# A change to a kernel

A Trainium2 kernel in raw Bass. Each change is traced through the code before it is run; then its result is given, and at the end why.

## The inputs

From the reference program:

~~~python
D_MODEL = 1024
BATCH = 1
SEQ = 1024
DEPTH = 1
N_META = 16
LEAD = 128
N_PAD = LEAD - N_META
BLOCK = 128
HG_HEADS = 8
HG_DK = 128
HG_DV = 128
HG_WIDTH = HG_HEADS * HG_DK
HG_CHUNK = 16
MLA_HEADS = 16
MLA_NOPE = 128
MLA_ROPE = 64
MLA_V = 128
MLA_Q_RANK = 384
MLA_KV_RANK = 256
MLA_SCALE = (MLA_NOPE + MLA_ROPE) ** -0.5
ROPE_BASE = 10000.0
PEER_HEADS = 8
PEER_NKEYS = 128
PEER_N = PEER_NKEYS * PEER_NKEYS
PEER_HALF = 128
PEER_QDIM = 2 * PEER_HALF
PEER_TOPK = 16
ALPHA = (2 * DEPTH) ** 0.25
BETA = (8 * DEPTH) ** -0.25
EPS = 1e-5
IN_SIZES = (HG_WIDTH, HG_WIDTH, HG_WIDTH, HG_WIDTH, MLA_Q_RANK, MLA_KV_RANK, MLA_ROPE, D_MODEL, D_MODEL)
IN_WIDTH = 4 * HG_WIDTH + MLA_Q_RANK + MLA_KV_RANK + MLA_ROPE + 2 * D_MODEL
kernel_name = 'hybrid_hgrn2_mla_peer_block'
_drawn_inputs = setup_inputs
def setup_inputs(seed: int = 0) -> dict:
    key = jax.random.key(seed)
    ks = jax.random.split(key, 20)
    nrm = jax.random.normal
    f32 = jnp.float32
    L = DEPTH
    return {
        'x': nrm(ks[0], (BATCH, SEQ, D_MODEL), f32),
        'meta_tokens': nrm(ks[1], (N_META, D_MODEL), f32),
        'hgrn_lb_logits': 0.1 * nrm(ks[2], (DEPTH + 1, HG_WIDTH), f32),
        'w_in': nrm(ks[3], (L, D_MODEL, IN_WIDTH), f32) * D_MODEL ** -0.5,
        'q_norm_gain': 1.0 + 0.01 * nrm(ks[4], (L, MLA_Q_RANK), f32),
        'kv_norm_gain': 1.0 + 0.01 * nrm(ks[5], (L, MLA_KV_RANK), f32),
        'w_uq': nrm(ks[6], (L, MLA_Q_RANK, MLA_HEADS * (MLA_NOPE + MLA_ROPE)), f32) * MLA_Q_RANK ** -0.5,
        'w_ukv': nrm(ks[7], (L, MLA_KV_RANK, MLA_HEADS * (MLA_NOPE + MLA_V)), f32) * MLA_KV_RANK ** -0.5,
        'hgrn_norm_gain': 1.0 + 0.01 * nrm(ks[8], (L, HG_WIDTH), f32),
        'w_proj_hgrn': nrm(ks[9], (L, HG_WIDTH, D_MODEL), f32) * HG_WIDTH ** -0.5,
        'w_proj_mla': nrm(ks[10], (L, MLA_HEADS * MLA_V, D_MODEL), f32) * (MLA_HEADS * MLA_V) ** -0.5,
        'w_out': nrm(ks[11], (L, D_MODEL, D_MODEL), f32) * (BETA * D_MODEL ** -0.5),
        'ln1_gain': 1.0 + 0.01 * nrm(ks[12], (L, D_MODEL), f32),
        'ln1_bias': 0.01 * nrm(ks[13], (L, D_MODEL), f32),
        'peer_query': nrm(ks[14], (L, D_MODEL, PEER_HEADS * PEER_QDIM), f32) * D_MODEL ** -0.5,
        'peer_sub_keys': nrm(ks[15], (L, PEER_HEADS, 2, PEER_NKEYS, PEER_HALF), f32) * PEER_HALF ** -0.5,
        'peer_u': nrm(ks[16], (L, PEER_N, D_MODEL), f32) * D_MODEL ** -0.5,
        'peer_v': nrm(ks[17], (L, PEER_N, D_MODEL), f32) * BETA,
        'ln2_gain': 1.0 + 0.01 * nrm(ks[18], (L, D_MODEL), f32),
        'ln2_bias': 0.01 * nrm(ks[19], (L, D_MODEL), f32),
    }
def setup_inputs(seed=0):
    import zlib
    import numpy as np
    out = dict(_drawn_inputs(seed))
    spreads = {}
    factors = {'q_norm_gain': 8.0,
     'kv_norm_gain': 8.0,
     'hgrn_norm_gain': 20.788,
     'ln2_gain': 33.629,
     'ln2_bias': 33.009}
    for name, (base, spread) in spreads.items():
        noise = np.random.default_rng([zlib.crc32(name.encode()), seed]).standard_normal(out[name].shape)
        drawn = base * np.exp(spread * noise) if base else spread * noise
        out[name] = jnp.asarray(drawn.astype(out[name].dtype))
    for name, factor in factors.items():
        out[name] = (out[name] * factor).astype(out[name].dtype)
    return out
~~~

## The kernel

This version passes the check below. Parts that the changes do not touch are left out, as marked.

~~~python
from contextlib import ExitStack
import numpy as np
import concourse.bass as bass
from concourse import mybir
F32 = mybir.dt.float32
U32 = mybir.dt.uint32
U8 = mybir.dt.uint8
ALU = mybir.AluOpType
ACT = mybir.ActivationFunctionType
AX = mybir.AxisListType.X
P = 128
D = 1024
KD = D // P
SEQ = 1024
META = 16
HALF = 256
NH = SEQ // HALF
NB = HALF // P
NBLK = SEQ // P
KEYS = META + SEQ
CHUNK = 16
PAIR = 2 * CHUNK
NPAIR = HALF // PAIR
HG = 8
MH = 16
QT, KVT = 3, 2
ROPE = 64
SCALE = float((128 + ROPE) ** -0.5)
PH = 8
TOP = 16
NSEL = PH * TOP
ALPHA = float(2 ** 0.25)
EPS = 1e-5
NEG = -1e30
DVC = 10 + NB
STEPS = 4
ROUNDS = NSEL // STEPS
GSLOT = STEPS * NB
GELU_A, GELU_B = 0.044715, 0.7978845608028654
C_ID, C_ONE, C_MA, C_NS, C_END = 0, P, 2 * P, 2 * P + HALF, 2 * P + 2 * HALF
C_CAUS = C_END + HALF
C_IOTA = C_CAUS + P
C_COS = C_IOTA + 32
C_SIN = C_COS + KEYS
C_W = C_SIN + KEYS
ARENA_W = 42400
def constants():
# ... lines 48 to 52 left out
    tl = t % P
    c[:, C_MA:C_MA + HALF] = (s[:, None] <= tl) & (s[:, None] // CHUNK == tl // CHUNK)
    c[:, C_NS:C_NS + HALF] = t % CHUNK != 0
    c[:, C_END:C_END + HALF] = t % CHUNK == CHUNK - 1
    c[:, C_CAUS:C_CAUS + P] = np.where(s[None, :] <= s[:, None], 0.0, NEG)
    c[:, C_IOTA:C_IOTA + 32] = np.arange(32) % 16
    inv = (np.float32(10000.0) ** (-np.arange(32, dtype=np.float32) / np.float32(32))).astype(np.float32)
    ang = np.arange(KEYS, dtype=np.float32)[None, :] * inv[:, None]
    c[:, C_COS:C_COS + KEYS] = np.tile(np.cos(ang), (4, 1))
    c[:, C_SIN:C_SIN + KEYS] = np.concatenate([-np.sin(ang), np.sin(ang)] * 2)
    cross = (s[:, None] // PAIR == tl // PAIR) & (s[:, None] // CHUNK % 2 == 0) & (tl // CHUNK % 2 == 1)
    return c, cross.astype(np.float32)
def build_program(nc, a):
    with ExitStack() as ctx:
        def sb(name, shape, dt=F32, where=ctx):
            return where.enter_context(nc.sbuf_tensor(name, shape, dt))
# ... lines 69 to 76 left out
        sem = {n: ctx.enter_context(nc.semaphore("s_" + n)) for n in names}
        got = [ctx.enter_context(nc.semaphore(f"s_got{i}")) for i in range(GSLOT)]
        stage_done = ctx.enter_context(nc.semaphore("s_stage_done"))
        def end_stage(eng, n):
            eng.drain().then_inc(stage_done, 1)
            eng.wait_ge(stage_done, 5 * n + 5)
        def apart(eng):
            eng.sem_inc(sem["apart"], 1)
        PS = ctx.enter_context(nc.psum_tensor("PS", [P, 8 * 512], F32))
        def bank(i):
            return PS[:, 512 * i:512 * i + HALF]
        def wide(i):
            return PS[:, 512 * i:512 * i + 512]
        C = sb("C", [P, C_W])
        MB = sb("MB", [P, HALF], U8)
        PV = sb("PV", [P, 29])
        small = sb("small", [P, 64])
        fcol = small[:, 56:59]
        LB, OML = small[:, 0:8], small[:, 8:16]
        EPSC = small[:, 16:17]
# ... lines 97 to 99 left out
        EIDX = sb("EIDX", [P, NB, NSEL], U32)
        GATE = sb("GATE", [P, NB, NSEL])
        XM = sb("XM", [P, KD, META])
        ident, ones = C[:, C_ID:C_ID + P], C[:, C_ONE:C_ONE + P]
        ARENA = sb("ARENA", [P, ARENA_W])
        top = [0]
        def at(off):
            top[0] = off
        def new(n):
            v = ARENA[:, top[0]:top[0] + n]
            top[0] += n
            assert top[0] <= ARENA_W
            return v
        def new3(x, y):
            return new(x * y).rearrange("p (x y) -> p x y", x=x)
        def new4(x, y, z):
            return new(x * y * z).rearrange("p (x y z) -> p x y z", x=x, y=y)
        at(0)
        ROW = [new(2 * D) for _ in range(GSLOT)]
        HB, ACC = new3(NB, D), new3(NB, D)
        IDX = [new(NB).bitcast(U32) for _ in range(STEPS)]
        ga_, gx_, gz_, gt_, gu_, gw_ = (new(GSLOT) for _ in range(6))
        st2 = new(16)
        BASE = top[0]
        XT = new3(KD, HALF)
        YH = new3(HG, HALF)
        YM = new3(MH, HALF)
# ... lines 127 to 151 left out
        V = new3(NBLK + 1, 2 * P)
        PR = [new(KEYS) for _ in range(2)]
# ... lines 154 to 156 left out
        MIX = new3(KD, HALF)
# ... lines 158 to 161 left out
        HT = new3(KD, HALF)
        XK = new3(NB, D)
# ... lines 164 to 166 left out
        WO = new3(KD, D)
# ... lines 168 to 188 left out
        def jobs_of(hf):
            nfull = NB * (hf + 1)
            out = [("qrA", None), ("qn", 0), ("qrB", None), ("qn", 1)]
            out += [("kn", (e, c, min(512, META + HALF * (hf + 1) - c)))
                    for c in range(0, META + HALF * (hf + 1), 512) for e in range(2)]
            out += [("v", (j, 2)) for j in range(0, nfull, 2)] + [("v", (nfull, 1))]
            return [(what, arg, 7 - i % 2, i // 2) for i, (what, arg) in enumerate(out)]
        def bank_jobs(hf, b):
            return sum(j[2] == b for j in jobs_of(hf))
        def before(count, hf, u):
            return count(hf) * u + 8 * sum(count(x) for x in range(hf))
        def groups_of(hf):
            out, n = [], 0
            for i in range(2 * NB):
                tiles = list(range(NB * hf + i % NB + 2))
                here = []
                for c in range(0, len(tiles), 4):
                    here.append((tiles[c:c + 4], 3 + n % 2, n // 2))
                    n += 1
                out.append(here)
            return out
        def bank_groups(hf, b):
            return sum(g[1] == b for here in groups_of(hf) for g in here)
        def keys_of(hf, b):
            return META + HALF * hf + P * (b + 1)
        def rows_of(hf, b, tile):
            return P if tile < NB * hf + b + 1 else META
        def cols(b):
            return slice(P * b, P * b + P)
# ... lines 218 to 275 left out
        def _(pe):
            def mm(out, lhsT, rhs, start, stop):
                return pe.matmul(out, lhsT, rhs, start=start, stop=stop, skip_group_check=True)
            def product(out, w, x, n=KD):
                for kt in range(n):
                    last = mm(out, w(kt), x(kt), kt == 0, kt == n - 1)
                return last
# ... lines 283 to 302 left out
            for hf in range(NH):
                def project(g, name):
# ... lines 305 to 310 left out
                    for i in range(NB if name == "I" else 1):
                        for kt in range(KD):
                            if name == "I":
                                last = mm(bank(b)[:, cols(i)], XT[:, kt, cols(i)], w[:, kt, :], kt == 0, kt == KD - 1)
                            else:
                                last = mm(bank(b), w[:, kt, :], XT[:, kt, :], kt == 0, kt == KD - 1)
                            if kt == KD - 1 and i == (NB if name == "I" else 1) - 1:
                                last.then_inc(sem[name], 1)
                            yield
                def all_of(steps):
                    for _ in steps:
                        pass
                def head(g, following):
                    pe.wait_ge(sem["ks32"], g + 1)
                    pe.wait_ge(sem["st"], g * NPAIR)
# ... lines 326 to 343 left out
                    more = iter(())
                    if following:
                        def both():
                            yield from project(g + 1, "F")
                            yield from project(g + 1, "G")
                        more = both()
                    pe.wait_ge(sem["qd32"], g + 1)
                    for p in range(NPAIR):
# ... lines 352 to 356 left out
                        mm(u, ksT[r:r + 32, c:c + P], isb[r:r + 32, c:c + P], True, True).then_inc(sem["St"], 1)
                        next(more, None)
                        next(more, None)
                        if p == 0:
                            pe.wait_ge(sem["S0"], g + 1)
                        else:
                            pe.wait_ge(sem["st"], g * NPAIR + p)
                        mm(bank(6)[:, 32 * p:32 * p + 32], Spp[p % 2], qd32[:, 32 * p:32 * p + 32], False,
                           True).then_inc(sem["inter"], 1)
                    all_of(more)
                    if following:
                        all_of(project(g + 1, "Q"))
                    pe.wait_ge(sem["sq"], g + 1)
                    mm(bank(4), ones, sqh, True, True).then_inc(sem["ms"], 1)
                    if following:
                        all_of(project(g + 1, "I"))
                pe.wait_ge(sem["xt_in"], 16 * hf + 16)
                for name in "FGQI":
                    all_of(project(HG * hf, name))
                with pe.Fori(0, HG - 1) as h:
                    head(h + HG * hf, True)
# ... lines 378 to 399 left out
                def pair(u):
                    G = u + 8 * hf
# ... lines 402 to 423 left out
                    def scores(i):
                        e, b = divmod(i, NB)
                        nk = keys_of(hf, b)
                        pe.wait_ge(sem["exp"], G * 2 * NB + i)
                        for c in range(0, nk, 512):
                            n = min(512, nk - c)
                            mm(PS[:, c:c + n], qn[e][:, cols(b)], kn[e][:, c:c + n], True, False)
                            last = mm(PS[:, c:c + n], qr[ROPE * e:ROPE * e + ROPE, cols(b)],
                                      krT[ROPE * e:ROPE * e + ROPE, c:c + n], False, True)
                        last.then_inc(sem["Sm"], 1)
                    def turn(i, group):
                        tiles, bk, n = group
                        pe.wait_ge(sem[f"pe{bk}"], before(lambda x: bank_groups(x, bk), hf, u) + n)
                        for s, t in enumerate(tiles):
                            r = rows_of(hf, i % NB, t)
                            last = pe.transpose(wide(bk)[0:r, cols(s)], PR[i % 2][:, P * t:P * t + r], ident)
                        last.then_inc(sem[f"pt{bk}"], 1)
                    def values(i, group):
                        e, b = divmod(i, NB)
                        tiles, bk, n = group
                        pe.wait_ge(sem[f"pe{bk}"], before(lambda x: bank_groups(x, bk), hf, u) + (n + 1))
                        for s, t in enumerate(tiles):
                            r = rows_of(hf, b, t)
                            last = mm(bank(5)[:, cols(b)], V[0:r, t, cols(e)], PTs[bk - 3][0:r, cols(s)],
                                      t == 0, r < P)
                        last.then_inc(sem[f"pv{bk}"], 1)
                    def output(i):
                        pe.wait_ge(sem["pn"], G * 2 * NB + (i + 1))
                        if i % NB == 0:
                            pe.wait_ge(sem["OE"], G * 2 + i // NB)
                        for n, group in enumerate(groups[i]):
                            turn(i, group)
                            if n:
                                values(i, groups[i][n - 1])
                        values(i, groups[i][-1])
# ... lines 459 to 466 left out
                with pe.Fori(0, KD) as n:
                    N = n + KD * hf
# ... lines 469 to 487 left out
                with pe.Fori(0, PH) as h:
                    H = h + PH * hf
# ... lines 490 to 496 left out
                        pe.wait_ge(sem["pqe"], H * 2 + (j + 1))
                        pe.wait_ge(sem["pse"], H * 2 + j)
                        for b in range(NB):
                            last = mm(bank(2 + j)[:, cols(b)], qT[j][:, cols(b)], wsk[:, j, :], True, True)
                        last.then_inc(sem["ps"], 1)
                end_stage(pe, 6 * hf + 5)
            end_stage(pe, 6 * NH)
        @block.scalar
        def _(act):
            def run(out, in_, func, done, **kw):
                return act.activation(out, in_, func, **kw).then_inc(sem[done], 1)
            def tanh(R, p):
                act.wait_ge(sem["g_z"], R * 2 * STEPS + (2 * p + 2))
                run(gt_[:, NB * p:NB * p + NB], gz_[:, NB * p:NB * p + NB], ACT.Tanh, "g_th", scale=GELU_B)
            def weigh(R, p):
                act.wait_ge(sem["g_w"], R * 2 * STEPS + (2 * p + 2))
                v = ROW[NB * p + 1][:, D:2 * D]
                run(v, v, ACT.Copy, "g_v", scale=gw_[:, NB * p + 1:NB * p + 2])
            def norm2(c):
                for b in range(NB):
                    n = NB * c + b
                    act.wait_ge(sem["q1"], 3 * n)
                    run(junk, ACC[:, b, :], ACT.Copy, "q1", accum_out=st2[:, 8 * b:8 * b + 1])
                    act.wait_ge(sem["q2"], n + 1)
                    act.wait_ge(sem["q1"], 3 * n + 1)
                    run(junk, ACC[:, b, :], ACT.Square, "q1", bias=st2[:, 8 * b + 1:8 * b + 2],
                        accum_out=st2[:, 8 * b + 2:8 * b + 3])
                    act.wait_ge(sem["q1"], 3 * n + 2)
                    run(st2[:, 8 * b + 3:8 * b + 4], st2[:, 8 * b + 2:8 * b + 3], ACT.Sqrt, "q1", scale=1.0 / D,
                        bias=EPSC)
            act.wait_ge(sem["lb_ready"], 3)
            run(small[:, 24:40], small[:, 24:40], ACT.Exp, "lb_ready")
            act.wait_ge(sem["m_F"], HG)
            run(msg, PS[:, 0:P], ACT.Sigmoid, "m_act")
            act.wait_ge(sem["m_I"], HG)
            run(miT[0:META, :], PS[0:META, 512:512 + HG * P], ACT.Copy, "m_act")
            act.wait_ge(sem["m_pe"], 1)
            run(mksT[0:META, :], PS[0:META, 1536:1536 + HG * P], ACT.Copy, "m_act")
            for hf in range(NH):
                def forget(g):
                    act.wait_ge(sem["F"], g + 1)
                    act.wait_ge(sem["f"], g * 2)
                    run(sg, bank(0), ACT.Sigmoid, "sig")
                def gate(g):
                    act.wait_ge(sem["G"], g + 1)
                    act.wait_ge(sem["t2"], g)
                    run(sg2, bank(1), ACT.Sigmoid, "sigG")
                def inputs(g):
                    act.wait_ge(sem["I"], g + 1)
                    act.wait_ge(sem["inter"], g * NPAIR)
                    run(isb, bank(3), ACT.Copy, "isb")
                def head(g, h, following):
                    act.wait_ge(sem["T"], g + 1)
                    act.wait_ge(sem["inter"], g * NPAIR)
                    run(ksT, bank(5), ACT.Copy, "ksT")
                    R = h + ROUNDS * (hf - 1)
                    for p in range(STEPS):
                        if hf:
                            tanh(R, p)
                            if p:
                                weigh(R, p - 1)
                        if following and p == 1:
                            forget(g + 1)
                    if following:
                        gate(g + 1)
                    if hf:
                        weigh(R, STEPS - 1)
                    act.wait_ge(sem["inter"], g * NPAIR + NPAIR)
                    act.wait_ge(sem["ms"], g)
                    run(sqh, bank(6), ACT.Square, "sq")
                    act.wait_ge(sem["ms"], g + 1)
                    act.wait_ge(sem["rs"], g)
                    run(std, bank(4), ACT.Sqrt, "std", scale=1.0 / P, bias=EPSC)
                    if following:
                        inputs(g + 1)
                forget(HG * hf)
                gate(HG * hf)
                inputs(HG * hf)
                with act.Fori(0, HG - 1) as h:
                    head(h + HG * hf, h, True)
                head(HG * hf + HG - 1, HG - 1, False)
                end_stage(act, 6 * hf)
                for i in range(QT + KVT):
                    act.wait_ge(sem["cj"], 7 * hf + i + 1)
                    run(csq[:, i, :], bank(i), ACT.Square, "csq")
                act.wait_ge(sem["mq"], hf + 1)
                run(cstd, bank(7), ACT.Sqrt, "stdq", scale=1.0 / (QT * P), bias=EPSC)
                act.wait_ge(sem["mkv"], hf + 1)
                act.wait_ge(sem["rsq"], hf + 1)
                run(cstd, bank(7), ACT.Sqrt, "stdkv", scale=1.0 / (KVT * P), bias=EPSC)
                if hf == 0:
                    act.wait_ge(sem["m_pe"], 3)
                    run(mcsq.rearrange("p a b -> p (a b)"), bank(7)[:, 0:KVT * META], ACT.Square, "m_act")
                    act.wait_ge(sem["m_pe"], 4)
                    run(mstd, bank(0)[:, 0:META], ACT.Sqrt, "m_act", scale=1.0 / (KVT * P), bias=EPSC)
                end_stage(act, 6 * hf + 1)
                groups = groups_of(hf)
                with act.Fori(0, 8) as u:
                    G = u + 8 * hf
                    for what, arg, b, n in jobs_of(hf):
                        if b == 7:
                            continue
                        act.wait_ge(sem["j6"], before(lambda x: bank_jobs(x, 6), hf, u) + (n + 1))
                        if what == "qn":
                            run(qn[arg], bank(6), ACT.Copy, "e6")
                        elif what == "kn":
                            e, c, n_ = arg
                            run(kn[e][:, c:c + n_], wide(6)[:, 0:n_], ACT.Copy, "e6")
                        else:
                            j, many = arg
                            r = P if many == 2 else META
                            run(V[0:r, j:j + many, :], wide(6)[0:r, 0:256 * many], ACT.Copy, "e6")
                        if hf and n < STEPS:
                            tanh(u * 2 + (ROUNDS * (hf - 1) + 8), n)
                            if n:
                                weigh(u * 2 + (ROUNDS * (hf - 1) + 8), n - 1)
                    if hf:
                        weigh(u * 2 + (ROUNDS * (hf - 1) + 8), STEPS - 1)
                    def copy_turned(i):
                        for tiles, bk, n in groups[i]:
                            if bk == 3:
                                act.wait_ge(sem["pt3"], before(lambda x: bank_groups(x, 3), hf, u) + (n + 1))
                                act.wait_ge(sem["pv3"], before(lambda x: bank_groups(x, 3), hf, u) + n)
                                full = [t for t in tiles if rows_of(hf, i % NB, t) == P]
                                if full:
                                    one = act.activation(PTs[0][:, 0:P * len(full)], wide(3)[:, 0:P * len(full)],
                                                         ACT.Copy)
                                if len(full) < len(tiles):
                                    s = len(full)
                                    one = act.activation(PTs[0][0:META, cols(s)], wide(3)[0:META, cols(s)], ACT.Copy)
                                one.then_inc(sem["pe3"], 1)
                        if i % NB == NB - 1:
                            act.wait_ge(sem[f"pv{bk}"], before(lambda x: bank_groups(x, bk), hf, u) + (n + 1))
                            run(YM[:, bass.ds(u * 2 + i // NB, 1), :], bank(5), ACT.Copy, "OE")
                    for i in range(2 * NB):
# ... lines 632 to 637 left out
                        if hf:
                            tanh(u * 2 + (ROUNDS * (hf - 1) + 9), i)
                            if i:
                                weigh(u * 2 + (ROUNDS * (hf - 1) + 9), i - 1)
                    copy_turned(2 * NB - 1)
                    if hf:
                        weigh(u * 2 + (ROUNDS * (hf - 1) + 9), STEPS - 1)
                end_stage(act, 6 * hf + 2)
                with act.Fori(0, KD) as n:
                    N = n + KD * hf
# ... lines 648 to 653 left out
                    if hf:
                        for p in range(STEPS):
                            tanh(n + (ROUNDS * (hf - 1) + 24), p)
                            if p:
                                weigh(n + (ROUNDS * (hf - 1) + 24), p - 1)
                        weigh(n + (ROUNDS * (hf - 1) + 24), STEPS - 1)
                end_stage(act, 6 * hf + 3)
                if hf:
# ... lines 662 to 681 left out
                def queries_and_scores(H):
                    for j in range(2):
                        act.wait_ge(sem["pq"], H * 2 + (j + 1))
                        act.wait_ge(sem["ps"], H * 2 + j)
                        run(qT[j], bank(j), ACT.Copy, "pqe")
                    for j in range(2):
                        act.wait_ge(sem["ps"], H * 2 + (j + 1))
                        act.wait_ge(sem["t2nd"], H * 2)
                        run(SS[:, j, :, :], bank(2 + j), ACT.Copy, "pse")
                def softmax(H):
                    act.wait_ge(sem["gmx"], H + 1)
                    act.wait_ge(sem["dvc"], H * DVC)
                    run(ge, gd, ACT.Exp, "gex")
# ... lines 695 to 700 left out
            with act.Fori(0, ROUNDS) as q:
                for p in range(STEPS):
                    tanh(q + ROUNDS * (NH - 1), p)
                    if p:
                        weigh(q + ROUNDS * (NH - 1), p - 1)
                weigh(q + ROUNDS * (NH - 1), STEPS - 1)
            end_stage(act, 6 * NH)
            norm2(NH - 1)
        @block.vector
        def _(dve):
            tt, ts, stt = dve.tensor_tensor, dve.tensor_scalar, dve.scalar_tensor_tensor
            def experts(R, first):
                def weight(p):
                    K = R * STEPS + p
                    mine = slice(NB * p, NB * p + NB)
                    dve.wait_ge(sem["g_th"], K + 1)
                    stt(gu_[:, mine], gt_[:, mine], 1.0, ga_[:, mine], ALU.add, ALU.mult).then_inc(sem["g_w"], 1)
                    yield
                    dve.wait_ge(sem["g_w"], K * 2 + 1)
                    k = first + p
                    stt(gw_[:, mine].unsqueeze(2), gu_[:, mine].unsqueeze(2), 0.5, GATE[:, :, bass.ds(k, 1)],
                        ALU.mult, ALU.mult).then_inc(sem["g_w"], 1)
                    yield
                    dve.wait_ge(sem["g_w"], K * 2 + 2)
                    dve.wait_ge(sem["accv"], K)
                    stt(ACC[:, 0, :], ROW[NB * p][:, D:2 * D], gw_[:, NB * p:NB * p + 1], ACC[:, 0, :],
                        ALU.mult, ALU.add).then_inc(sem["accv"], 1)
                for p in range(STEPS):
                    K = R * STEPS + p
                    mine = slice(NB * p, NB * p + NB)
                    before_ = weight(p - 1) if p else iter(())
                    for b in range(NB):
                        s = NB * p + b
                        dve.wait_ge(got[s], R * 16 + 16)
                        dve.tensor_tensor_reduce(ROW[s][:, 0:D], ROW[s][:, 0:D], HB[:, b, :], 1.0, 0.0, ALU.mult,
                                                 ALU.add, ga_[:, s:s + 1]).then_inc(sem["g_dot"], 1)
                        next(before_, None)
                        yield
                    dve.wait_ge(sem["g_dot"], K * NB + NB)
                    stt(gx_[:, mine], ga_[:, mine], GELU_A, ga_[:, mine], ALU.mult, ALU.mult
                        ).then_inc(sem["g_z"], 1)
                    next(before_, None)
                    dve.wait_ge(sem["g_z"], K * 2 + 1)
                    stt(gz_[:, mine], gx_[:, mine], 1.0, ga_[:, mine], ALU.add, ALU.mult).then_inc(sem["g_z"], 1)
                    yield
                for _ in weight(STEPS - 1):
                    pass
            def norm2(c):
                dve.wait_ge(sem["q_in"], 16 * (c + 2))
                for b in range(NB):
                    n = NB * c + b
                    dve.wait_ge(sem["q1"], 3 * n + 1)
                    ts(st2[:, 8 * b + 1:8 * b + 2], st2[:, 8 * b:8 * b + 1], -1.0 / D, None, ALU.mult
                       ).then_inc(sem["q2"], 1)
                    dve.wait_ge(sem["q1"], 3 * n + 3)
# ... lines 756 to 762 left out
                    tt(ACC[:, b, :], ACC[:, b, :], LN2[:, 1, :], ALU.add).then_inc(sem["qd"], 1)
            def all_of(steps):
                for _ in steps:
                    pass
            NOTSTART, END = C[:, C_NS:C_NS + HALF], C[:, C_END:C_END + HALF]
# ... lines 768 to 802 left out
            for hf in range(NH):
                def chain(g):
                    dve.wait_ge(sem["sig"], g + 1)
                    dve.wait_ge(sem["k"], g)
                    dve.wait_ge(sem["ebi"], g)
                    dve.wait_ge(sem["est"], g)
                    dve.wait_ge(sem["qd16"], g)
                    ts(f, sg, fcol[:, 1:2], fcol[:, 0:1], ALU.mult, ALU.add).then_inc(sem["f"], 2)
                    yield
                    dve.wait_ge(sem["f"], g * 2 + 2)
                    tt(fm[:, 0:HALF], f, NOTSTART, ALU.mult).then_inc(sem["fm"], 1)
                    yield
                    dve.wait_ge(sem["fm"], g + 1)
                    dve.wait_ge(sem["ks16"], g)
                    dve.tensor_tensor_scan(est[:, ::-1], fm[:, HALF:0:-1], END[:, ::-1], 0.0, ALU.mult, ALU.add
                                           ).then_inc(sem["est"], 1)
                    tt(fs, f, fm[:, 0:HALF], ALU.subtract).then_inc(sem["fs"], 1)
                    yield
                    dve.wait_ge(sem["fs"], g + 1)
                    dve.wait_ge(sem["D"], g)
                    dve.wait_ge(sem["qd32"], g)
                    dve.tensor_tensor_scan(eb, fm[:, 0:HALF], fs, 0.0, ALU.mult, ALU.add).then_inc(sem["eb"], 1)
                    yield
                    dve.wait_ge(sem["eb"], g + 1)
                    dve.wait_ge(sem["ki"], g)
                    dve.reciprocal(ebi, eb).then_inc(sem["ebi"], 1)
                def queries(g):
                    dve.wait_ge(sem["Q"], g + 1)
                    dve.wait_ge(sem["M2"], g)
                    dve.wait_ge(sem["qd32"], g)
                    tt(qd16, bank(2), eb, ALU.mult).then_inc(sem["qd16"], 1)
                def gate(g):
                    dve.wait_ge(sem["sigG"], g + 1)
                    dve.wait_ge(sem["y"], g)
                    tt(t2, bank(1), sg2, ALU.mult).then_inc(sem["t2"], 1)
                def columns(g, h):
                    dve.wait_ge(sem["f"], g * 2)
                    apart(dve)
                    dve.tensor_copy(fcol[:, 0:1], LB[:, bass.ds(h, 1)]).then_inc(sem["fcol"], 1)
                    dve.tensor_copy(fcol[:, 1:2], OML[:, bass.ds(h, 1)]).then_inc(sem["fcol"], 1)
                    dve.wait_ge(sem["fcol"], g * 2 + 2)
                def head(g, h, following):
                    dve.wait_ge(sem["M1"], g + 1)
                    dve.wait_ge(sem["inter"], g * NPAIR)
                    tt(sc, bank(4), C[:, C_MA:C_MA + HALF], ALU.mult).then_inc(sem["sA"], 1)
                    dve.wait_ge(sem["y1"], g)
                    apart(dve)
                    dve.tensor_copy(fcol[:, 2:3], PV[:, bass.ds(h + 16, 1)]).then_inc(sem["gcol"], 1)
                    dve.tensor_copy(Spp[0], S_all[:, bass.ds(h, 1), :]).then_inc(sem["S0"], 1)
                    dve.wait_ge(sem["M2"], g + 1)
                    dve.wait_ge(sem["sA"], g + 1)
                    apart(dve)
                    dve.copy_predicated(sc, MB[:], bank(5)).then_inc(sem["sc"], 1)
                    dve.wait_ge(sem["D"], g + 1)
                    dve.wait_ge(sem["S0"], g + 1)
                    ex = experts(h + ROUNDS * (hf - 1), h * STEPS) if hf else iter(())
                    following_gates = iter(())
                    for p in range(NPAIR):
                        dve.wait_ge(sem["St"], g * NPAIR + (p + 1))
                        dve.wait_ge(sem["inter"], g * NPAIR + p)
                        if p:
                            dve.wait_ge(sem["st"], g * NPAIR + p)
                        stt(Spp[(p + 1) % 2], Spp[p % 2], Dp[:, p:p + 1], bank(7 if p % 2 == 0 else 5)[:, 0:P],
                            ALU.mult, ALU.add).then_inc(sem["st"], 1)
                        next(ex, None)
                        if p % 2:
                            next(ex, None)
                        if p == 4 and following:
                            columns(g + 1, h + 1)
                            following_gates = chain(g + 1)
                        if p >= 4:
                            next(following_gates, None)
                    dve.wait_ge(sem["st"], g * NPAIR + NPAIR)
                    apart(dve)
                    dve.tensor_copy(S_all[:, bass.ds(h, 1), :], Spp[0]).then_inc(sem["Sb"], 1)
                    all_of(following_gates)
                    all_of(ex)
                    if following:
                        queries(g + 1)
                    dve.wait_ge(sem["std"], g + 1)
                    dve.wait_ge(sem["y"], g)
                    dve.reciprocal(rs, std).then_inc(sem["rs"], 1)
                    dve.wait_ge(sem["rs"], g + 1)
                    stt(y1, bank(6), fcol[:, 2:3], rs, ALU.mult, ALU.mult).then_inc(sem["y1"], 1)
                    dve.wait_ge(sem["y1"], g + 1)
                    tt(YH[:, bass.ds(h, 1), :], y1.unsqueeze(1), t2.unsqueeze(1), ALU.mult).then_inc(sem["y"], 1)
                    if following:
                        gate(g + 1)
                    dve.wait_ge(sem["Sb"], g + 1)
                    apart(dve)
                columns(HG * hf, 0)
                all_of(chain(HG * hf))
                gate(HG * hf)
                queries(HG * hf)
                with dve.Fori(0, HG - 1) as h:
                    head(h + HG * hf, h, True)
                head(HG * hf + HG - 1, HG - 1, False)
                end_stage(dve, 6 * hf)
                t0 = META + HALF * hf
                dve.wait_ge(sem["stdq"], hf + 1)
                dve.reciprocal(crs, cstd).then_inc(sem["rsq"], 1)
                dve.wait_ge(sem["rsq"], hf + 1)
                for i in range(QT):
                    stt(cqn[:, i, :], bank(i), PV[:, 24 + i:25 + i], crs, ALU.mult, ALU.mult).then_inc(sem["cn"], 1)
                dve.wait_ge(sem["stdkv"], hf + 1)
                dve.wait_ge(sem["cn"], QT * hf + QT)
                dve.reciprocal(crs, cstd).then_inc(sem["rskv"], 1)
                dve.wait_ge(sem["rskv"], hf + 1)
                for i in range(KVT):
                    stt(ckvn[:, i, t0:t0 + HALF], bank(QT + i), PV[:, 27 + i:28 + i], crs, ALU.mult, ALU.mult
                        ).then_inc(sem["ckn"], 1)
                dve.wait_ge(sem["cj"], 7 * hf + 7)
                tt(kta, bank(5), C[:, C_COS + t0:C_COS + t0 + HALF], ALU.mult).then_inc(sem["krA"], 1)
                tt(ktb, bank(6), C[:, C_SIN + t0:C_SIN + t0 + HALF], ALU.mult).then_inc(sem["krB"], 1)
                dve.wait_ge(sem["krA"], hf + 1)
                dve.wait_ge(sem["krB"], hf + 1)
                tt(krT[:, t0:t0 + HALF], kta, ktb, ALU.add).then_inc(sem["kr"], 1)
                if hf == 0:
                    dve.wait_ge(sem["m_act"], 5)
                    dve.reciprocal(mrs, mstd).then_inc(sem["m_dve"], 1)
                    dve.wait_ge(sem["m_dve"], 6)
                    for i in range(KVT):
                        stt(ckvn[:, i, 0:META], bank(7)[:, META * i:META * i + META], PV[:, 27 + i:28 + i], mrs,
                            ALU.mult, ALU.mult).then_inc(sem["m_dve"], 1)
                    tt(mka, bank(7)[:, 2 * META:3 * META], C[:, C_COS:C_COS + META], ALU.mult
                       ).then_inc(sem["m_dve"], 1)
                    tt(mkb, bank(7)[:, 3 * META:4 * META], C[:, C_SIN:C_SIN + META], ALU.mult
                       ).then_inc(sem["m_dve"], 1)
                    dve.wait_ge(sem["m_dve"], 10)
                    tt(krT[:, 0:META], mka, mkb, ALU.add).then_inc(sem["m_dve"], 1)
                end_stage(dve, 6 * hf + 1)
                groups = groups_of(hf)
                with dve.Fori(0, 8) as u:
                    G = u + 8 * hf
                    for what, arg, b, n in jobs_of(hf):
                        if b == 6:
                            continue
                        if n == 0 and hf:
                            ex = experts(u * 2 + (ROUNDS * (hf - 1) + 8), u * (2 * STEPS) + 8 * STEPS)
                        dve.wait_ge(sem["j7"], before(lambda x: bank_jobs(x, 7), hf, u) + (n + 1))
                        if what == "qrA":
                            dve.wait_ge(sem["e7"], before(lambda x: bank_jobs(x, 7), hf, u))
                            tt(qra, bank(7), C[:, C_COS + t0:C_COS + t0 + HALF], ALU.mult).then_inc(sem["e7"], 1)
                        elif what == "qrB":
                            tt(qrb, bank(7), C[:, C_SIN + t0:C_SIN + t0 + HALF], ALU.mult).then_inc(sem["qrb"], 1)
# ... lines 948 to 952 left out
                        else:
                            j, many = arg
                            r = P if many == 2 else META
                            dve.tensor_copy(V[0:r, j:j + many, :], wide(7)[0:r, 0:256 * many]).then_inc(sem["e7"], 1)
                        if hf and n < STEPS:
                            for _ in range(3):
                                next(ex)
                    if hf:
                        all_of(ex)
                        ex = experts(u * 2 + (ROUNDS * (hf - 1) + 9), u * (2 * STEPS) + 9 * STEPS)
                    def copy_turned(i):
                        for tiles, bk, n in groups[i]:
                            if bk == 4:
                                dve.wait_ge(sem["pt4"], before(lambda x: bank_groups(x, 4), hf, u) + (n + 1))
                                dve.wait_ge(sem["pv4"], before(lambda x: bank_groups(x, 4), hf, u) + n)
                                full = [t for t in tiles if rows_of(hf, i % NB, t) == P]
                                if full:
                                    one = dve.tensor_copy(PTs[1][:, 0:P * len(full)], wide(4)[:, 0:P * len(full)])
                                if len(full) < len(tiles):
                                    s = len(full)
                                    one = dve.tensor_copy(PTs[1][0:META, cols(s)], wide(4)[0:META, cols(s)])
                                one.then_inc(sem["pe4"], 1)
                    for i in range(2 * NB):
# ... lines 976 to 982 left out
                        dve.wait_ge(sem["mx"], G * 2 * NB + (i + 1))
                        ts(smx[:, 2 + i % 2:3 + i % 2], smx[:, i % 2:i % 2 + 1], -SCALE, None, ALU.mult
                           ).then_inc(sem["ngm"], 1)
                        if i:
# ... lines 987 to 991 left out
                        if hf:
                            for _ in range(3):
                                next(ex)
                    copy_turned(2 * NB - 1)
                    if hf:
                        all_of(ex)
                end_stage(dve, 6 * hf + 2)
                with dve.Fori(0, KD) as n:
                    N = n + KD * hf
                    ex = experts(n + (ROUNDS * (hf - 1) + 24), n * STEPS + 24 * STEPS) if hf else iter(())
                    for _ in range(6):
                        next(ex, None)
                    dve.wait_ge(sem["pya"], N + 1)
                    dve.wait_ge(sem["sga"], N + 1)
# ... lines 1006 to 1011 left out
                    tt(MIX[:, bass.ds(n, 1), :], mm1.unsqueeze(1), mm2.unsqueeze(1), ALU.add).then_inc(sem["mix"], 1)
                    all_of(ex)
                end_stage(dve, 6 * hf + 3)
                if hf:
# ... lines 1016 to 1018 left out
                for b in range(NB):
# ... lines 1020 to 1031 left out
                    dve.wait_ge(sem["nd"], 4 * n + 1)
                    ts(st1[:, c0 + 2:c0 + 3], st1[:, c0 + 2:c0 + 3], -1.0 / D, None, ALU.mult
                       ).then_inc(sem["n2"], 1)
                    dve.wait_ge(sem["n4"], n + 1)
# ... lines 1036 to 1045 left out
                with dve.Fori(0, PH) as h:
                    H = h + PH * hf
                    sets = [(j, b) for j in range(2) for b in range(NB)]
                    def wave(op, n, k, name, base):
                        for s in range(n):
                            op(s).then_inc(sem[name], 1)
                        dve.wait_ge(sem[name], base + n * k)
                        apart(dve)
# ... lines 1054 to 1058 left out
                    S = lambda s: SS[:, s // NB, s % NB, :]
# ... lines 1060 to 1081 left out
                    tt(gd, bv, bv[:, :, 0:1].to_broadcast([P, NB, TOP]), ALU.subtract).then_inc(sem["gmx"], 1)
                    ts(bs2[:, :, :, 0], bs, 4, None, ALU.logical_shift_right).then_inc(sem["dvc"], 1)
                    ts(bs2[:, :, :, 1], bs, 15, None, ALU.bitwise_and).then_inc(sem["dvc"], 1)
                    dve.wait_ge(sem["dvc"], H * DVC + 2)
                    dve.tensor_copy(bsf, bs2).then_inc(sem["dvc"], 1)
# ... lines 1087 to 1115 left out
            with dve.Fori(0, ROUNDS) as q:
                all_of(experts(q + ROUNDS * (NH - 1), q * STEPS))
            end_stage(dve, 6 * NH)
            norm2(NH - 1)
        @block.gpsimd
        def _(pool):
            tt, ts = pool.tensor_tensor, pool.tensor_scalar
            def gather(R, first, p):
                K = R * STEPS + p
                if not (isinstance(R, int) and R == 0):
                    pool.wait_ge(sem["accv"], (R - 1) * STEPS + (p + 1))
                    pool.wait_ge(sem["accp"], (R - 1) * STEPS + (p + 1))
                    apart(pool)
                pool.tensor_copy(IDX[p].unsqueeze(2), EIDX[:, :, bass.ds(first + p, 1)]).then_inc(sem["gidx"], 1)
                pool.wait_ge(sem["gidx"], K + 1)
                apart(pool)
                for b in range(NB):
                    pool.indirect_dma_start(ROW[NB * p + b], None, a["uv"], bass.IndirectOffsetOnAxis(
                        ap=IDX[p][:, b:b + 1], axis=0)).then_inc(got[NB * p + b], 16)
            def first_round(c):
                for p in range(STEPS):
                    gather(ROUNDS * c, 0, p)
            def experts(R, first, p, more=True):
                K = R * STEPS + p
                pool.wait_ge(sem["g_v"], K + 1)
                pool.wait_ge(sem["accp"], K)
                tt(ACC[:, 1, :], ACC[:, 1, :], ROW[NB * p + 1][:, D:2 * D], ALU.add).then_inc(sem["accp"], 1)
                if more:
                    gather(R + 1, first + STEPS, p)
            halves = lambda x: x.rearrange("p (n z t) -> p n z t", z=2, t=CHUNK)
            pool.wait_ge(sem["m_dve"], 2)
            ts(mk, mf, -1.0, 1.0, ALU.mult, ALU.add).then_inc(sem["m_pool"], 1)
            pool.wait_ge(sem["m_pool"], 1)
            pool.wait_ge(sem["m_dve"], 4)
            tt(mks, mk, mest, ALU.mult).then_inc(sem["m_pool"], 1)
            for hf in range(NH):
                if hf:
                    first_round(hf - 1)
                def keys(g):
                    pool.wait_ge(sem["f"], g * 2 + 2)
                    pool.wait_ge(sem["ks16"], g)
                    pool.wait_ge(sem["ki"], g)
                    apart(pool)
                    ts(k, f, -1.0, 1.0, ALU.mult, ALU.add).then_inc(sem["k"], 1)
                    pool.wait_ge(sem["k"], g + 1)
                    pool.wait_ge(sem["est"], g + 1)
                    pool.wait_ge(sem["M2"], g)
                    tt(ks16, k, est, ALU.mult).then_inc(sem["ks16"], 1)
                    pool.wait_ge(sem["eb"], g + 1)
                    pool.wait_ge(sem["ks16"], g + 1)
                    pool.wait_ge(sem["T"], g)
                    tt(halves(ks32)[:, :, 0, :], halves(ks16)[:, :, 0, :],
                       ends[:, :, 1, :].to_broadcast([P, NPAIR, CHUNK]), ALU.mult).then_inc(sem["ks32a"], 1)
                    pool.tensor_copy(halves(ks32)[:, :, 1, :], halves(ks16)[:, :, 1, :]).then_inc(sem["ks32"], 1)
                    pool.wait_ge(sem["ebi"], g + 1)
                    pool.wait_ge(sem["M1"], g)
                    tt(ki, k, ebi, ALU.mult).then_inc(sem["ki"], 1)
                def queries(g):
                    pool.wait_ge(sem["eb"], g + 1)
                    pool.wait_ge(sem["st"], g * NPAIR)
                    tt(Dp.unsqueeze(2), ends[:, :, 0, :], ends[:, :, 1, :], ALU.mult).then_inc(sem["D"], 1)
                    pool.wait_ge(sem["qd16"], g + 1)
                    pool.wait_ge(sem["inter"], g * NPAIR)
                    tt(halves(qd32)[:, :, 1, :], halves(qd16)[:, :, 1, :],
                       ends[:, :, 0, :].to_broadcast([P, NPAIR, CHUNK]), ALU.mult).then_inc(sem["qd32a"], 1)
                    pool.tensor_copy(halves(qd32)[:, :, 0, :], halves(qd16)[:, :, 0, :]).then_inc(sem["qd32"], 1)
                def round_and_next(h, following):
                    for p in range(STEPS):
                        if hf:
                            experts(h + ROUNDS * (hf - 1), h * STEPS, p)
                        if following and p == 1:
                            keys(h + (HG * hf + 1))
                    if following:
                        queries(h + (HG * hf + 1))
                ends = halves(eb)[:, :, :, CHUNK - 1:CHUNK]
                keys(HG * hf)
                queries(HG * hf)
                with pool.Fori(0, HG - 1) as h:
                    round_and_next(h, True)
                round_and_next(HG - 1, False)
                end_stage(pool, 6 * hf)
                end_stage(pool, 6 * hf + 1)
                with pool.Fori(0, 8) as u:
                    def step(j):
                        if hf:
                            experts(u * 2 + (ROUNDS * (hf - 1) + 8 + j // STEPS),
                                    u * (2 * STEPS) + (8 + j // STEPS) * STEPS, j % STEPS)
                    for j in range(STEPS - 1):
                        step(j)
                    for i in range(2 * NB):
                        nk = keys_of(hf, i % NB)
                        pool.wait_ge(sem["rcp"], (u + 8 * hf) * 2 * NB + (i + 1))
                        apart(pool)
                        ts(PR[i % 2][:, 0:nk], PR[i % 2][:, 0:nk], smx[:, 6 + i % 2:7 + i % 2], 1.0, ALU.mult,
                           ALU.mult).then_inc(sem["pn"], 1)
                        step(STEPS - 1 + i)
                    step(2 * STEPS - 1)
                end_stage(pool, 6 * hf + 2)
                if hf:
                    with pool.Fori(0, KD - 1) as n:
                        for p in range(STEPS):
                            experts(n + (ROUNDS * (hf - 1) + 24), n * STEPS + 24 * STEPS, p)
                    for p in range(STEPS):
                        experts(ROUNDS * hf - 1, NSEL - STEPS, p, more=False)
                for s in range(3, 6):
                    end_stage(pool, 6 * hf + s)
            first_round(NH - 1)
            with pool.Fori(0, ROUNDS - 1) as q:
                for p in range(STEPS):
                    experts(q + ROUNDS * (NH - 1), q * STEPS, p)
            for p in range(STEPS):
                experts(ROUNDS * NH - 1, NSEL - STEPS, p, more=False)
            end_stage(pool, 6 * NH)
def program(nc, a, out):
    build_program(nc, {**a, "out": out})
def kernel(**inputs):
    import concourse.bacc as bacc
    from concourse.bass_utils import run_bass_kernel_spmd
    x, w_in = inputs["x"][0], inputs["w_in"][0]
    w = {k: inputs[k][0] for k in ("w_uq", "w_ukv", "w_proj_hgrn", "w_proj_mla", "w_out", "peer_query",
                                   "peer_sub_keys", "peer_u", "peer_v")}
    def tiles(m):
        return m.reshape(-1, P, m.shape[1]).transpose(1, 0, 2)
    consts, cross = constants()
    q, f, i, g = (w_in[:, D * n:D * n + D] for n in range(4))
    whg = np.stack([tiles(m).reshape(P, KD, HG, P) for m in (f, g, q, i)])
    o = 4 * D
    cq, ckv, kr = w_in[:, o:o + 384], w_in[:, o + 384:o + 640], w_in[:, o + 640:o + 704]
    ga, gb = w_in[:, o + 704:o + 704 + D], w_in[:, o + 704 + D:]
    swap = np.concatenate([kr[:, 32:], kr[:, :32]], 1)
# ... lines 1246 to 1275 left out
    a = {k[3:]: nc.dram_tensor(k, v.shape, mybir.dt.from_np(v.dtype), kind="ExternalInput").ap()
         for k, v in arrays.items()}
    out = nc.dram_tensor("out_0", (NH, P, NB, D), F32, kind="ExternalOutput").ap()
# ... lines 1279 to 1282 left out
~~~

## The check

Each version is built for the chip and then run in the instruction-level simulator with its race detector on. The run must end, and the outputs must be finite and agree with the reference within bounds. A version can fail by a data race, a semaphore race, a deadlock, NaN or inf, wrong values, a read of memory that it has not written, or a refusal by the build. The simulator fills memory that was never written with NaN and refuses most reads of bytes that still belong to an earlier tile.

## Change 1, to the kernel above

~~~diff
--- before.py
+++ after.py
@@ -550,25 +550,30 @@
                     act.wait_ge(sem["inter"], g * NPAIR)
                     run(ksT, bank(5), ACT.Copy, "ksT")
                     R = h + ROUNDS * (hf - 1)
-                    for p in range(STEPS):
-                        if hf:
-                            tanh(R, p)
-                            if p:
-                                weigh(R, p - 1)
-                        if following and p == 1:
-                            forget(g + 1)
+                    if hf:
+                        tanh(R, 0)
+                        tanh(R, 1)
+                        weigh(R, 0)
+                    if following:
+                        forget(g + 1)
+                    if hf:
+                        tanh(R, 2)
+                        weigh(R, 1)
                     if following:
                         gate(g + 1)
-                    if hf:
-                        weigh(R, STEPS - 1)
                     act.wait_ge(sem["inter"], g * NPAIR + NPAIR)
                     act.wait_ge(sem["ms"], g)
                     run(sqh, bank(6), ACT.Square, "sq")
                     act.wait_ge(sem["ms"], g + 1)
                     act.wait_ge(sem["rs"], g)
                     run(std, bank(4), ACT.Sqrt, "std", scale=1.0 / P, bias=EPSC)
+                    if hf:
+                        tanh(R, 3)
+                        weigh(R, 2)
                     if following:
                         inputs(g + 1)
+                    if hf:
+                        weigh(R, 3)
                 forget(HG * hf)
                 gate(HG * hf)
                 inputs(HG * hf)
@@ -865,8 +870,6 @@
                         stt(Spp[(p + 1) % 2], Spp[p % 2], Dp[:, p:p + 1], bank(7 if p % 2 == 0 else 5)[:, 0:P],
                             ALU.mult, ALU.add).then_inc(sem["st"], 1)
                         next(ex, None)
-                        if p % 2:
-                            next(ex, None)
                         if p == 4 and following:
                             columns(g + 1, h + 1)
                             following_gates = chain(g + 1)
@@ -876,18 +879,21 @@
                     apart(dve)
                     dve.tensor_copy(S_all[:, bass.ds(h, 1), :], Spp[0]).then_inc(sem["Sb"], 1)
                     all_of(following_gates)
-                    all_of(ex)
                     if following:
                         queries(g + 1)
+                    next(ex, None)
                     dve.wait_ge(sem["std"], g + 1)
                     dve.wait_ge(sem["y"], g)
                     dve.reciprocal(rs, std).then_inc(sem["rs"], 1)
+                    next(ex, None)
                     dve.wait_ge(sem["rs"], g + 1)
                     stt(y1, bank(6), fcol[:, 2:3], rs, ALU.mult, ALU.mult).then_inc(sem["y1"], 1)
                     dve.wait_ge(sem["y1"], g + 1)
                     tt(YH[:, bass.ds(h, 1), :], y1.unsqueeze(1), t2.unsqueeze(1), ALU.mult).then_inc(sem["y"], 1)
+                    next(ex, None)
                     if following:
                         gate(g + 1)
+                    all_of(ex)
                     dve.wait_ge(sem["Sb"], g + 1)
                     apart(dve)
                 columns(HG * hf, 0)
@@ -1185,8 +1191,8 @@
                             experts(h + ROUNDS * (hf - 1), h * STEPS, p)
                         if following and p == 1:
                             keys(h + (HG * hf + 1))
-                    if following:
-                        queries(h + (HG * hf + 1))
+                        if following and p == 2:
+                            queries(h + (HG * hf + 1))
                 ends = halves(eb)[:, :, :, CHUNK - 1:CHUNK]
                 keys(HG * hf)
                 queries(HG * hf)
~~~

### Trace

1. The diff in order.
 - ACT `head`: the `for p in range(STEPS)` loop is unrolled. The new order is tanh 0, tanh 1, weigh 0, `forget(g + 1)`, tanh 2, weigh 1, `gate(g + 1)`, Square, Sqrt, tanh 3, weigh 2, `inputs(g + 1)`, weigh 3. Semaphores: g_z, g_th, g_w, g_v, sig, sigG, sq, std, isb. Banks read: 0, 1, 6, 4, 3.
 - DVE pair loop: the extra `next(ex, None)` on odd `p` is gone, leaving one advance per pair.
 - DVE tail: `all_of(ex)` moves from before `queries(g + 1)` to after `gate(g + 1)`. Single advances are added after `queries`, after the rs reciprocal and after the y product.
 - Pool `round_and_next`: `queries` moves from after the loop to after `experts` with p == 2. Buffers: Dp, qd32. Semaphores: D, qd32a, qd32.
 - No shape, tile or operand changes.

2. Sizes: HALF = 256, PAIR = 32, NPAIR = 8, NB = 2, STEPS = 4, ROUNDS = 32. With hf = 0, `ex` is `iter(())` and the ACT expert calls are skipped, so the first half only sees the `forget`, `gate`, `inputs` order and the Pool move.

3. hf = 0, is anything blocked? ACT runs ksT, `forget(g+1)`, `gate(g+1)`, Square, Sqrt, `inputs(g+1)`, which is the earlier order with the empty expert calls removed. Pool runs `keys(g+1)` at p == 1 and `queries(g+1)` at p == 2, with nothing between them. These are the same instructions in the same order as before, so hf = 0 is unchanged.

4. What each advance of the DVE `experts` generator issues:
 - Advance 1: dot p0 b0.
 - Advance 2: dot p0 b1.
 - Advance 3: gx and gz for p0, two increments of g_z.
 - Advance 4: dot p1 b0, then weight(0)'s first part, which waits `g_th` >= K + 1.
 - Advance 5: dot p1 b1, then weight(0)'s second part, so g_w reaches 2.
 - Advance 6: gx for p1, the ACC update for p0, gz for p1, so g_z reaches 4.
 - Advance 9 issues z for p2 and advance 12 issues z for p3. The 13th runs weight(3).

5. Advances against the pair number. Previously p = 0 made 1, p = 1 made 2 (total 3), p = 2 made 1 (4), p = 3 made 2 (6), p = 4 made 1 (7). Now the totals are 1, 2, 3, 4, 5 after p = 0..4, then 6, 7, 8 for p = 5..7. So after `next(ex, None)` at p = 4, advance 6 used to be done and now is not.

6. What does DVE wait for at p = 4? With `following` true, the code runs `columns(g + 1, h + 1)`, sets `following_gates = chain(g + 1)`, and then `if p >= 4: next(following_gates, None)` in the same trip. The generator's first line, before any yield, is `dve.wait_ge(sem["sig"], g + 1)`. With the argument g + 1 this needs sig >= g + 2. The printed increment of sig is `run(sg, bank(0), ACT.Sigmoid, "sig")` in `forget`.

7. What must ACT pass before that `forget(g + 1)`? For hf = 1, h = 0: g = 8 and R = 0 + 32 * 0 = 0.
 - `tanh(R, 0)` waits g_z >= 2, met by advance 3 at pair p = 2.
 - `tanh(R, 1)` waits `R * 2 * STEPS + (2 * p + 2)` = 4.
 - `weigh(R, 0)` waits g_w >= 2, met by advance 5 at pair p = 4.
 - Only then comes `forget(9)`, which would take sig from 9 to 10.
 Earlier sig increments: hf = 0 gives 8, and the `forget(HG * hf)` ahead of the loop gives the ninth.

8. Can g_z reach 4 before DVE stops at p = 4? Its increments come from `experts` in DVE alone. At that point advance 3 has given two, and the next two lie in advance 6, which DVE reaches only at pair p = 5. DVE stands at sig >= 10 in p = 4. ACT stands at g_z >= 4 in `tanh(0, 1)`. Each waits on a later instruction of the other's in-order queue.

9. Could R's base or older rounds provide the missing g_z? Round 0 is the first round ever run, because hf = 0 runs none, so g_z starts at 0 here. No surplus exists. In the passing order, advance 6 came at p = 3, so g_z was 4 before the sig wait, and ACT could run tanh 1, weigh 0 and `forget`. That explains why tanh 1 before `forget` was safe there.

10. Do other engines break the cycle? PE waits on st in its pair loop and increments neither sig nor g_z. Pool waits for g_v in `experts(0, 0, 0)`, needing weigh 0, which ACT has not reached. Neither can help.

11. Remaining places. The tail would be consistent: tanh 2 needs g_z = 6 from advance 9 after `queries(g+1)`. That call needs qd32 and M2 of head g, not Pool's `keys(g+1)`. `gate(g+1)` on DVE needs sigG, issued before Sqrt; tanh 3 needs advance 12, which follows DVE's `gate`. Pool's `queries` at p == 2 keeps its waits on eb, st, qd16 and inter. Some PE `head` and `project` waits are left out, but they do not bear on the cycle of step 8.

12. Weighing. The cycle sits in the first trip of the head loop of hf = 1, and every schedule meets it because both waits lie on in-order queues with no other producer. No data race or wrong address was found ahead of it, as hf = 0 is unchanged. Forecast: the run stops for ever, with DVE at the sig wait in pair 4 and ACT at the g_z wait of `tanh(R, 1)`.

Verdict before the run: it deadlocks (chance of passing: 3 in 100).

### Result

The version deadlocked.

~~~text
DeadlockException: Deadlock detected!
simulate(): machine quiescent with 23 timeline(s) still parked — deadlock:
  Core 0: DVE waits for ACT, ACT waits for DVE.
  The program has branches, so an instruction said to be still to come may never run.
  Core 0: DVE is stuck at I-5709 (EventSemaphore, just before kernel.py:815): s_sig (Sem114) is 9 and must be >= 10. ACT I-3660 (Activation, kernel.py:507) would add 1, but comes 5 instructions after I-3651, where ACT is stuck; 4 more instructions would add to it.
  Core 0: ACT is stuck at I-3651 (Activation, kernel.py:507): s_g_z (Sem223) is 2 and must be >= 4. DVE I-5655 (TensorScalarPtr, kernel.py:745) adds 1 on each pass of its loop, and DVE is stuck in that loop at I-5709; 127 more instructions would add to it.
  Core 0: PE is stuck at I-1448 (Matmult, kernel.py:278): s_st (Sem1
~~~

## Trying a fix

Step 8 found this cycle: DVE's `s_sig` is 9 and needs 10, while ACT's `s_g_z` is 2 and needs 4 in `tanh(R, 1)`. The repair must put `forget(g + 1)` ahead of that wait, which keeps the single DVE advance per pair.

~~~diff
--- before.py
+++ after.py
@@ -553,9 +553,9 @@
                     if hf:
                         tanh(R, 0)
-                        tanh(R, 1)
-                        weigh(R, 0)
                     if following:
                         forget(g + 1)
                     if hf:
+                        tanh(R, 1)
+                        weigh(R, 0)
                         tanh(R, 2)
                         weigh(R, 1)
~~~

`tanh(R, 0)` needs only advance 3, and `forget(g + 1)` needs F, which PE's projection steps should supply by pair 3. DVE then passes pair 4, and advance 6 feeds `tanh(R, 1)`. In the tail, advances 9 and 12 precede the waits on std and on tanh 3, so no second cycle appears. The sg and bank 0 hazards keep their explicit waits. The remaining risk is a wait in the left-out PE lines or a race that the deadlock hid. Chance of passing: 88 in 100.

The patched version passed the check.

The run confirms that moving `forget(g + 1)` cures the deadlock, without adding a wait; no race appeared in the simulator, and the patched version was not run on a chip. The "must" in the paragraph before the diff is too strong: a second advance on odd p would also feed `tanh(R, 1)`, but undoes part of the change. The forecast's F by pair 3 fits the printed two steps a pair and eight steps of F, but it also rests on PE lines that are left out. Given up: ACT's `tanh(R, 1)` and `weigh(R, 0)` before `forget`.

## Why change 1 failed

The deciding rule is that a queue held by a wait does not pass it, so an increment on which that wait depends, directly or through another queue, must not stand behind it. The message shows this, and the Trainium skill's PSUM page calls the ScalarE and VectorE queues strict FIFO.

Before the change, the extra `next(ex, None)` on odd p protected ACT's order: the sixth advance came before `chain(g + 1)` was entered. A chip would hang in the same way (not run).

The trace in hindsight. The forecast before the first run was right. Step 8 decided it, on the counts of steps 4, 5 and 7, which hold on a recount. Step 10 speaks of PE, whose `head` and `project` are partly left out; the message shows PE parked on `s_st` and names DVE and ACT as waiting for each other. Step 11 gives `queries(g + 1)` only the waits on qd32 and M2; it also waits for Q of head g + 1. Its finding that the rearranged tail is consistent is borne out by the patched version, which keeps the later advances and the Pool `queries` at p == 2 and passes in the simulator.

To carry over. When a change alters where one engine advances an interleaved generator, recount for each cross-engine wait which advance supplies its increments. Then check that the other engine's instruction needed before that advance does not stand behind the same wait.
